# A change to a kernel

A Trainium2 kernel in raw Bass. Each change is traced through the code before it is run; then its result is given, and at the end why.

## The inputs

From the reference program:

~~~python
D_MODEL = 1024
BATCH = 1
SEQ = 512
DEPTH = 1
CHUNK = 64
QBLK = 128
A_QBLK = CHUNK
HEAD_DIM = 64
A_HEADS = 8
A_DIM = A_HEADS * HEAD_DIM
IDX_HEADS = 8
IDX_DIM = 64
TOPK_MAX = 256
B_HEADS = 8
B_DIM = B_HEADS * HEAD_DIM
C_HEADS = 4
C_HEAD_DIM = 128
C_DIM = C_HEADS * C_HEAD_DIM
N_MEM = 256
N_BRANCH = 3
D_FF = ((8 * D_MODEL // 3 + 255) // 256) * 256
REL_BUCKETS = 32
REL_MAX_DIST = 128
EPS = 1e-6
SPLIT_SIZES = (A_DIM, A_DIM, A_DIM, IDX_HEADS * IDX_DIM, IDX_DIM, IDX_HEADS,
               B_DIM, B_DIM, B_DIM, C_DIM, N_BRANCH * D_MODEL)
N_IN = sum(SPLIT_SIZES)
DEPTH_2 = 2
N_A = DEPTH_2 // 2
N_B = DEPTH_2 - N_A
PLE_DIM = 256
ROPE_THETA = 10000.0
A_HEADS_2 = 4
A_DQK = 128
A_DV = 256
A_QK = A_HEADS_2 * A_DQK
A_VW = A_HEADS_2 * A_DV
A_CONV = 4
A_CHUNK = 64
A_COLS = 2 * A_QK + 3 * A_VW + 2 * A_HEADS_2
B_KV_HEADS = 4
B_HD = 128
DILATED_GROUPS = ((128, 1), (512, 4), (2048, 16))
B_GROUPS = len(DILATED_GROUPS)
B_QW = B_GROUPS * B_KV_HEADS * B_HD
def setup_inputs(seed=0):
    out = dict(first_inputs(seed))
    for name, value in second_inputs(seed + 1).items():
        if name != "x":
            out[name + "_2"] = value
    return out
def setup_inputs(seed=0):
    import zlib
    import numpy as np
    out = dict(_drawn_inputs(seed))
    spreads = {}
    factors = {'b_gate': 8.0,
     'g_mem': 8.0,
     'g_mix_post': 3.319,
     'g_ffn_pre': 3.147,
     'g_ffn_post': 4.719,
     'hnorm_a_2': 3.598,
     'norm_kv_2': 8.0,
     'knorm_2': 8.0,
     'norm_b_2': 8.0,
     'qnorm_b_2': 8.0,
     'ple_norm_2': 7.307}
    for name, (base, spread) in spreads.items():
        noise = np.random.default_rng([zlib.crc32(name.encode()), seed]).standard_normal(out[name].shape)
        drawn = base * np.exp(spread * noise) if base else spread * noise
        out[name] = __import__('jax').numpy.asarray(drawn.astype(out[name].dtype))
    for name, factor in factors.items():
        out[name] = (out[name] * factor).astype(out[name].dtype)
    return out
~~~

## The kernel

This version passes the check below. Parts that the changes do not touch are left out, as marked.

~~~python
from contextlib import ExitStack
import math
import numpy as np
import concourse.bass as bass
from concourse import mybir
F32 = mybir.dt.float32
F32R = mybir.dt.float32r
ALU = mybir.AluOpType
ACT = mybir.ActivationFunctionType
AX_X = mybir.AxisListType.X
ds = bass.ds
P = 128
S = 512
# ... lines 14 to 16 left out
SLAB = 2048
# ... lines 18 to 30 left out
STAGES = [("mk", 2), ("mv", 2), ("cq", 2), ("ik", 1), ("iq", 2), ("aqk", 4), ("av", 2), ("bqk", 4),
          ("bv", 2), ("gate", 24), ("wout", 4), ("ffn_in", NF), ("ffn_out", NF // 2),
          ("gt2", 1), ("qk2", 4), ("v2", 4), ("o2", 4), ("z2", 4), ("wout2", 4), ("pp0", 1), ("pg0", 4),
          ("kv3", 4), ("q3", 6), ("z3", 2), ("wout3", 2), ("pp1", 1), ("pg1", 4)]
WHOLE = ("wout", "ffn_out", "pp0", "pp1")
SHARES = {"wout": (0, 1), "ffn_out": (0, 1), "pp0": (4, 4), "pp1": (4, 4), "gt2": (0, 1), "o2": (8, 0), "z2": (8, 8), "kv3": (2, 6), "q3": (0, 12), "pg0": (8, 0),
          "pg1": (8, 0), "wout2": (0, 8), "wout3": (0, 8)}
BASE, EV_A, EV_V, COUNT = {}, {}, {}, dict(STAGES)
# ... lines 39 to 41 left out
        BASE[name], EV_A[name], EV_V[name] = g, a, v
# ... lines 43 to 59 left out
SEAMS = {"ffnA": "ffn_in", "a2A": "gt2"}
# ... lines 61 to 76 left out
SQ = {n: i for i, n in enumerate(["ident", "ntri", "nones", "bmask", "mmask", "adm"])}
# ... lines 78 to 81 left out
def constants():
    p, f = np.arange(P)[:, None], np.arange(P)[None, :]
    sq = np.zeros((P, len(SQ), P), np.float32)
    sq[:, SQ["ident"]] = p == f
    sq[:, SQ["ntri"]] = -1.0 * (p >= f)
    sq[:, SQ["nones"]] = -1.0
    sq[:, SQ["bmask"]] = p < f
    sq[:, SQ["mmask"]] = np.where(p <= f, 0.0, NEG)
    sq[:, SQ["adm"]] = np.where((p < 64) & (f >= 64), FILL, 0.0)
# ... lines 91 to 105 left out
    return {"c_sq": sq.reshape(P, -1), "c_onehot": onehot, "c_rope": rope, "c_dil": dil}
# ... lines 107 to 129 left out
def over_slabs(eng, stage, body, first=0, count=None, unroll=2):
# ... lines 131 to 142 left out
def _program(nc, A, ctx):
# ... lines 144 to 149 left out
    def sem(name):
        return ctx.enter_context(nc.semaphore(name))
    resid = place("resid", 0, NT * D)
    R3 = resid[:].rearrange("p (t d) -> p t d", t=NT)
    raw = place("raw", 16, 2 * SLAB)
    w_hi = place("w_hi", 32, 2 * SLAB, F32R)
    w_lo = place("w_lo", 48, 2 * SLAB, F32R)
    h_hi = place("h_hi", 64, KD * S, F32R)
    h_lo = place("h_lo", 80, KD * S, F32R)
    sq = place("sq", 96, len(SQ) * P)
# ... lines 160 to 187 left out
    def const(name):
        return sq[:, SQ[name] * P:(SQ[name] + 1) * P]
# ... lines 190 to 232 left out
    convsig = [arena(f"convsig{a}", 69 + 2 * a, S) for a in range(2)]
    decay = [arena("decay0", 65, PACK), place("decay1", 99.5, PACK)]
    wts = [arena("wts0", 70, PACK), place("wts1", 85, PACK)]
    rows4 = [arena(n, 75 + 2 * i, S, parts=4) for i, n in enumerate(["i_row", "f_row", "nf_row", "a_row", "m_row", "em_row"])]
    i_row, f_row, nf_row, a_row, m_row, em_row = rows4
    m_all = [arena(f"m_all{h}", 75 + 2 * h, S) for h in range(3)] + [place("m_all3", 106.5, S)]
    y2_hi, y2_lo = arena("y2_hi", 0, KD * S, F32R), arena("y2_lo", 65, KD * S, F32R)
    ple_proj, ple_gate = arena("ple_proj", 33, ROW), arena("ple_gate", 49, ROW)
    p_rows = place("p_rows", 64, NT * 256)
    pT_hi, pT_lo = place("pT_hi", 68, 2 * S, F32R), place("pT_lo", 72, 2 * S, F32R)
    hk_hi, hk_lo = arena("hk_hi", 0, KD * S, F32R), arena("hk_lo", 16, KD * S, F32R)
    xs_b = arena("xs_b", 48, ROW)
    k3, v3 = arena("k3", 40, NT * HALF), arena("v3", 32, NT * HALF)
    k3T, z3T = arena("k3T", 24, 4 * S), arena("z3T", 40, 4 * S)
    q3 = [arena(f"q3{g}", 48 + 8 * g, NT * HALF) for g in range(3)]
    q3T = arena("q3T", 0, 12 * S)
    rope_gc, rope_gs = arena("rope_gc", 72, NT * P), arena("rope_gs", 74, NT * P)
    rope_u = [arena("rope_u0", 76, HALF), arena("rope_u1", 82, HALF)]
    rope_sq = arena("rope_sq", 84, NT * HALF)
    p_rows2 = arena("p_rows2", 78, NT * 256)
    pT2_hi, pT2_lo = arena("pT2_hi", 48, 2 * S, F32R), arena("pT2_lo", 52, 2 * S, F32R)
    prob3 = [arena(f"prob3{a}", 64 + 6 * a, 3 * S) for a in range(4)]
    prob3T = [place(f"prob3T{a}", 80 + 2 * a, S) for a in range(2)]
    prob_y = place("prob_y", 84, S)
    y3_hi, y3_lo = place("y3_hi", 64, 4 * S, F32R), place("y3_lo", 72, 4 * S, F32R)
    banks = ctx.enter_context(nc.psum_tensor("banks", [P, 8, 512], F32))
    flat = banks[:].rearrange("p b n -> p (b n)")
    scratch = nc.dram_tensor("bias_scratch", (8, SPAN), F32, kind="Internal")
    row_scratch = nc.dram_tensor("row_scratch", (4, S), F32, kind="Internal")
# ... lines 262 to 267 stand in the diff
    row_out, row_in = sem("stabiliser_row_out"), sem("stabiliser_rows_in")
    slab_in = [sem("slab_in0"), sem("slab_in1")]
    hi_made, lo_made, slab_used = sem("hi_made"), sem("lo_made"), sem("slab_used")
    ev_a, ev_v = sem("emptied_by_scalar"), sem("emptied_by_vector")
    raw_init = sem("raw_init")
    t_done, t_hi, t_lo = sem("transposed"), sem("transposed_hi"), sem("transposed_lo")
    n_sq, n_ms, n_rs, n_xs = sem("norm_sumsq"), sem("norm_meansq"), sem("norm_rstd"), sem("norm_scaled")
    n_xs_act = sem("norm_scaled_by_act")
    r_tile, r_cols, tile_done = sem("resid_tile_updated"), sem("resid_cols_updated"), sem("whole_tile_done")
    chain_v, chain_a = sem("vector_chain"), sem("scalar_chain")
    col_made, bias_mm, bias_row_made = sem("col_made"), sem("bias_mm"), sem("bias_row_made")
    x_mm, x_relu, x_acc = sem("index_mm"), sem("index_relu"), sem("index_acc")
    at_log, at_neg, at_exp, at_norm = sem("logits"), sem("logits_negated"), sem("exponents"), sem("probs")
    at_tr, at_trc, at_out, at_hi, at_lo = (sem(n) for n in ("probs_T", "probs_T_copied", "attn_out", "attn_hi", "attn_lo"))
    selected = sem("selected")
    sums_made, st_sl = sem("sums_constants"), sem("stick_sp_lo")
    at_y = sem("attn_bank_read")
    mask_made, offset_made = sem("masks_made"), sem("offset_made")
    st_z, st_ln, st_sp, st_r, st_a, st_am, st_pv, st_hi, st_lo = (sem(n) for n in (
        "stick_z", "stick_ln", "stick_sp", "stick_r", "stick_a", "stick_masked", "stick_pv", "stick_hi", "stick_lo"))
    cv, cv_sig = sem("conv_done"), sem("conv_sig")
    merge_step, ffn_step = sem("merge_step"), sem("ffn_step")
    lo_merged, lo_ffn, cv_mul = sem("merged_lo_made"), sem("ffn_lo_made"), sem("conv_first_silu")
    iw_T, iw_made = sem("index_weights_T"), sem("index_weights")
    m_abs, m_rows, m_colT, m_cols = (sem(n) for n in ("gate_rows_ln", "gate_rows", "gate_cols_T", "gate_cols"))
    m_s, m_e, m_em, m_w, m_out, m_h, m_ss, m_ms, m_rs, m_y = (sem(n) for n in (
        "mlstm_s", "mlstm_decay", "mlstm_masked", "mlstm_w", "mlstm_out", "mlstm_h", "mlstm_ss", "mlstm_ms", "mlstm_rs", "mlstm_y"))
    v1_ones = sem("v1_ones")
    rp_pow = sem("rope_k_pow")
    rp_sq, rp_ms, rp_rs, rp_done, rp_T, rp_Tc = (sem(n) for n in (
        "rope_squares", "rope_ms", "rope_rs", "rope_done", "rope_T", "rope_T_copied"))
    w_sum = sem("window_sums")
    iq_lo = sem("first_index_query_lo")
    seam_lo, rows_made = sem("seam_slab_lo_piece"), sem("projected_rows_gained")
    first_lo = sem("first_slabs_lo")
    out_done = sem("out_done")
    def slot_of(tensor, slot, words=SLAB):
        return tensor[:, slot * SLAB:slot * SLAB + words]
    def wait_tile(eng, stage, t, c=0):
# ... lines 307 to 312 left out
    LATER, FIRST = slice(512, PACK), slice(0, 512)
# ... lines 314 to 322 left out
    def _(sp):
        first = slot_of(raw, 0).rearrange("p (k c) -> p k c", k=KD)
        def first_slab(k0, n, loaded):
            sp.dma_start(first[:, k0:k0 + n], A["w_mem_kv"][k0 * P:(k0 + n) * P, 0:256].rearrange("(k p) c -> p k c", p=P)).then_inc(loaded, 16)
        sp.dma_start(sq[:, 0:P], A["c_sq"][:, 0:P]).then_inc(ld_ident, 16)
        first_slab(0, 4, first_rows)
        for t in range(2):
            sp.dma_start(mem_rows[:, t * D:(t + 1) * D], A["mem"][t * P:(t + 1) * P, :]).then_inc(ld_mem[t], 16)
        first_slab(4, 2, slab_in[0])
        first_slab(6, 2, slab_in[0])
        def load(stage, pieces, first=0, count=None, unroll=2):
            def body(i, s, j):
                g, slot, _ = at(BASE[stage], i, s, unroll)
                if BASE[stage] + s >= 2:
                    sp.wait_ge(lo_made, g - 1)
                for dst, src in pieces(slot, s, j):
                    sp.dma_start(dst, src).then_inc(slab_in[slot], 16)
            over_slabs(sp, stage, body, first, count, unroll)
        def columns(w, c0, rows=D, width=256):
            kt = rows // P
            def pieces(slot, s, j):
                dst = slot_of(raw, slot, kt * width).rearrange("p (k c) -> p k c", k=kt)
                src = w[:, ds(c0 + width * j, width)].rearrange("(k p) c -> p k c", p=P)
                return [(dst[:, q:q + kt // 2], src[:, q:q + kt // 2]) for q in (0, kt // 2)]
            return pieces
        def load_wide(stage, w):
            per = COUNT[stage] // WIDE[stage]
            for s in range(COUNT[stage]):
                g = BASE[stage] + s
                c, row = s // per, s % per * HALF
                dst = slot_of(raw, g % 2).rearrange("p (k c) -> p k c", k=4)
                sp.wait_ge(lo_made, g - 1)
                for q in (0, 2):
                    sp.dma_start(dst[:, q:q + 2], w[row + q * P:row + (q + 2) * P, HALF * c:HALF * (c + 1)].rearrange("(k p) c -> p k c", p=P)
                                 ).then_inc(slab_in[g % 2], 16)
        def full_rows(w):
            def pieces(slot, s, j):
                return [(slot_of(raw, slot)[:, q * D:(q + 1) * D], w[ds(256 * j + q * P, P), :]) for q in range(2)]
            return pieces
        def index_pieces(slot, s, j):
            dst = slot_of(raw, slot, KD * IK_W).rearrange("p (k c) -> p k c", k=KD)
            src = w_in[:, C_IK:C_IK + IK_W].rearrange("(k p) c -> p k c", p=P)
            return [(dst[:, q:q + 4], src[:, q:q + 4]) for q in (0, 4)]
        load("mk", columns(A["w_mem_kv"], 0), 1, 1)
        for row, v in ((40, A["norm_b_2"]), (48, A["ple_norm_2"][0]), (56, A["ple_norm_2"][1]), (V_BGATE, A["b_gate"])):
            sp.dma_start(vec_rows[row:row + v.shape[0] // P, :], v.rearrange("(k p) -> k p", p=P)).then_inc(ld_vec, 16)
        for t in (0, 2):
# ... lines 370 to 376 stand in the diff
        load("iq", columns(w_in, C_IQ))
        load("aqk", columns(w_in, C_AQ))
        load("av", columns(w_in, C_AV))
        load("bqk", columns(w_in, C_BQ))
        load("bv", columns(w_in, C_BV))
        with sp.Fori(0, KD // 2) as i:
            for s in range(6):
                g, slot, _ = at(BASE["gate"], i, s, 6)
                branch, col0 = s % 3, (2 * i + s // 3) * P
                up = A[("w_up_a", "w_up_b", "w_up_c")[branch]]
                sp.wait_ge(lo_made, g - 1)
                sp.dma_start(slot_of(raw, slot, KD * P).rearrange("p (k c) -> p k c", k=KD),
                             w_in[:, ds(C_GATE + branch * D + col0, P)].rearrange("(k p) c -> p k c", p=P)).then_inc(slab_in[slot], 16)
                sp.dma_start(slot_of(raw, slot, 12 * P)[:, KD * P:].rearrange("p (k c) -> p k c", k=4),
                             up[:, ds(col0, P)].rearrange("(k p) c -> p k c", p=P)).then_inc(slab_in[slot], 16)
        load("wout", full_rows(A["w_out"]))
        def ffn_pieces(slot, s, j):
            dst = slot_of(raw, slot).rearrange("p (b k c) -> p b k c", b=2, k=KD)
            return [(dst[:, b], A["w_ffn_in"][:, ds(b * D_FF + j * P, P)].rearrange("(k p) c -> p k c", p=P)) for b in range(2)]
        load("ffn_in", ffn_pieces)
        load("ffn_out", full_rows(A["w_ffn_out"]))
        def gate_pieces(slot, s, j):
            dst = slot_of(raw, slot, KD * P).rearrange("p (k c) -> p k c", k=KD)
            return [(dst[:, :, 32 * b:32 * b + 4], A["w_in_a_2"][:, 4096 + 4 * b:4100 + 4 * b].rearrange("(k p) c -> p k c", p=P))
                    for b in range(2)]
        load("gt2", gate_pieces)
        load("qk2", columns(A["w_in_a_2"], 0))
        load_wide("v2", A["w_in_a_2"][:, 1024:2048])
# ... lines 405 to 415 left out
        for c in range(2):
            for t in range(NT):
                sp.wait_ge(r_cols, 8 + 4 * c + t + 1)
                sp.dma_start(A["out"][t * P:(t + 1) * P, HALF * c:HALF * (c + 1)], R3[:, t, HALF * c:HALF * (c + 1)]).then_inc(out_done, 16)
        sp.wait_ge(out_done, 128)
    @block.gpsimd
    def _(pool):
        pool.memset(half_neg[:], -0.5).then_inc(raw_init, 1)
        def split_lo(g0, g1):
            def one(g, slot):
                pool.wait_ge(hi_made, g + 1)
                pool.tensor_tensor(slot_of(w_lo, slot), slot_of(raw, slot), slot_of(w_hi, slot).bitcast(F32),
                                   ALU.subtract).then_inc(lo_made, 1)
# ... lines 429 to 438 left out
        def lo_quarter(g, quarter, piece_made=None):
            c = slice((g % 2) * SLAB + quarter * SLAB // 4, (g % 2) * SLAB + (quarter + 1) * SLAB // 4)
            if g < BASE["cq"] and quarter < 2:
                pool.wait_ge(first_half_hi, g + 1)
            else:
                pool.wait_ge(hi_made, g + 1)
            ins = pool.tensor_tensor(w_lo[:, c], raw[:, c], w_hi[:, c].bitcast(F32), ALU.subtract)
            if quarter == 3:
                ins.then_inc(lo_made, 1)
            elif piece_made is not None:
                ins.then_inc(piece_made, 1)
        roots = [0]
        def root(norm, width=NT, first=0):
            c = slice(NT * NORMS[norm] + first, NT * NORMS[norm] + first + width)
            roots[0] += 1
            pool.wait_ge(n_ms, roots[0])
            pool.tensor_tensor(rstd[:, c], meansq[:, c], half_neg[:, 0:width], ALU.pow).then_inc(n_rs, 1)
        def roots_and_pieces(post, pre, first, second):
            root(post, 1, 0)
            root(post, 1, 1)
            root(pre, 1, 0)
            root(pre, 1, 1)
            pool.wait_ge(n_xs, SCALED[pre + "A"] + 2)
            first(0)
            first(1)
            root(post, 1, 2)
            first(2)
            first(3)
            second(0)
# ... lines 468 to 474 stand in the diff
                ins = pool.affine_select(out=part, in_=part, pattern=[[0, 2], [1, P]], compare_op=ALU.is_gt if strict else ALU.is_ge,
                                         fill=0.0, base=0, channel_multiplier=-1)
            ins.then_inc(done, 1)
        pool.wait_ge(raw_init, 1)
        for g in range(BASE["mk"], BASE["cq"] + 1):
            for quarter in range(4):
                lo_quarter(g, quarter, first_lo)
                if (g, quarter) == (BASE["mk"] + 1, 3):
                    root("mem", 2)
                if (g, quarter) == (BASE["mv"], 3):
                    root("x")
        split_lo(BASE["cq"] + 1, BASE["ik"])
        pool.wait_ge(hi_made, BASE["ik"] + 1)
        w = KD * IK_W
        pool.tensor_tensor(slot_of(w_lo, BASE["ik"] % 2, w), slot_of(raw, BASE["ik"] % 2, w), slot_of(w_hi, BASE["ik"] % 2, w).bitcast(F32),
                           ALU.subtract).then_inc(lo_made, 1)
        for g in range(BASE["iq"], BASE["aqk"] + 2):
            for quarter in range(4):
                lo_quarter(g, quarter, iq_lo if g == BASE["iq"] else None)
        split_lo(BASE["aqk"] + 2, BASE["bqk"] + 1)
        pool.wait_ge(mask_made, 1)
        pool.wait_ge(ld_bias, 16)
        for u in range(32):
            h, t = head_and_tile(u)
            n = (t + 1) * P
            if u >= 2:
                pool.wait_ge(at_neg, 16 + u - 1)
            pool.tensor_tensor(offset[u % 2][:, 0:n], bias[:, h * S:(h + 1) * S][:, 0:n][:, ::-1], masks[:, ROW_AT[t]:ROW_AT[t] + n],
# ... lines 503 to 512 left out
        def ffn_piece(s):
            return lambda n: lo_quarter(BASE["ffn_in"] + s, (0, 2, 1, 3)[n], seam_lo)
        def gate_row_piece(n):
            if n < 2:
                g = BASE["gt2"]
                c = slice((g % 2) * SLAB + n * SLAB // 4, (g % 2) * SLAB + (n + 1) * SLAB // 4)
                pool.wait_ge(hi_made, g + 1)
                pool.tensor_tensor(w_lo[:, c], raw[:, c], w_hi[:, c].bitcast(F32), ALU.subtract).then_inc(lo_made if n else seam_lo, 1)
        split_lo(BASE["gate"] + 2, BASE["ffn_in"])
        roots_and_pieces("post", "ffn", ffn_piece(0), ffn_piece(1))
        for quarter in range(4):
            lo_quarter(BASE["ffn_in"] + 2, quarter, seam_lo)
        split_lo(BASE["ffn_in"] + 3, BASE["gt2"])
        roots_and_pieces("fpost", "a2", gate_row_piece, lambda n: lo_quarter(BASE["qk2"], n, seam_lo))
        for quarter in range(4):
            lo_quarter(BASE["qk2"] + 1, quarter, seam_lo)
        split_lo(BASE["qk2"] + 2, BASE["wout2"] + 1)
# ... lines 530 to 577 left out
    def _(pe):
# ... lines 579 to 584 left out
        def transposes(name, rows, tiles, tok_tiles=NT, first=0, first_tile=0):
            scaled = SCALED.get(name)
            for k in range(first, first + tiles):
# ... lines 588 to 595 left out
                if name in SEAMS and k == 3:
                    second = name == "a2A"
                    pe.wait_ge(rows_made, 3 * second + 3)
                    pe.wait_ge(n_sq, squares_no("fpost" if second else "post", 2, False))
# ... lines 600 to 606 left out
        def wait_slab(stage, i, s, j, unroll=2, whole=True):
# ... lines 608 to 613 left out
            if whole:
                pe.wait_ge(lo_made, g + 1)
# ... lines 616 to 632 left out
        def in_quarters(stage, s, ready=None):
            g = BASE[stage] + s
            def both(k):
# ... lines 636 to 639 left out
                elif k == 6:
                    pe.wait_ge(lo_made, g + 1)
            return both
        def gemm_T(stage, x_hi, x_lo, kt=KD, tok=S, first=0, count=None, after=None, whole=True):
            def body(i, s, j, ready=None):
                slot = wait_slab(stage, i, s, j, whole=whole or ready is None)
                hi = slot_of(w_hi, slot).rearrange("p (k c) -> p k c", k=kt)
                lo = slot_of(w_lo, slot).rearrange("p (k c) -> p k c", k=kt)
# ... lines 648 to 655 left out
        def gemm_wide(stage, c, x_hi, x_lo, half, kt=KD, ready=None, bank_free=None, between=None, after_tile=None):
            per = kt // 4
            for s in range(per):
                g = BASE[stage] + per * c + s
                pe.wait_ge(lo_made, g + 1)
                hi, lo = (slot_of(w, g % 2).rearrange("p (k c) -> p k c", k=4) for w in (w_hi, w_lo))
                if s and between is not None:
                    between()
                for t in range(NT):
                    if s == 0 and bank_free is not None:
                        bank_free(t)
                    for k in range(4 * s, 4 * s + 4):
                        if t == 0 and ready is not None:
                            ready(k)
                        at_ = slice(k * S + t * P, k * S + (t + 1) * P)
# ... lines 671 to 679 left out
        def gemm_rows(stage, x_hi, x_lo, kt=KD, tok=S, width=256, first=0, count=None, after=None, between=None, whole=True, begun=0):
            def body(i, s, j, ready=None):
                slot = wait_slab(stage, i, s, j, whole=whole or ready is None)
                hi = slot_of(w_hi, slot, kt * width).rearrange("p (k c) -> p k c", k=kt)
                lo = slot_of(w_lo, slot, kt * width).rearrange("p (k c) -> p k c", k=kt)
                tiles = tok // P
                order = [(t, k) for t in range(tiles) for k in range(kt)] if tok == S else [(t, k) for k in range(kt) for t in range(tiles)]
                for t, k in order[begun:]:
                    b, c = divmod(t, tiles // 2)
                    if between is not None and (t, k) == (1, 0):
                        between()
                    at_ = slice(k * tok + t * P, k * tok + (t + 1) * P)
                    if t == 0 and ready is not None:
                        ready(k)
                    ins = mm3(banks[:, 2 * slot + b, c * width:(c + 1) * width], x_hi[:, at_], x_lo[:, at_],
                              hi[:, k, :], lo[:, k, :], k == 0, k == kt - 1)
                ins.then_inc(slab_used, 1)
            slabs_after(after, stage, body, first, count)
        pe.wait_ge(ld_onehot, 32)
        mm(banks[0:8, 2, 0:512], rel_sb[:], onehot[:, 0:512], True, True)
        mm(banks[0:8, 3, 0:SPAN - 512], rel_sb[:], onehot[:, 512:SPAN], True, True).then_inc(bias_mm, 1)
        pe.wait_ge(ld_ident, 16)
        pe.wait_ge(ld_vec0, 64)
        pe.transpose(banks[:, 7, 0:32], vec_rows[0:32, :], const("ident")[0:32, 0:32]).then_inc(col_made, 1)
        pe.wait_ge(col_made, 2)
        pe.wait_ge(bias_row_made, 1)
        for t in range(2):
            pe.wait_ge(ld_mem[t], 16)
        transposes("mem", rows_of(mem_rows), 6, 2)
        def mem_rows_ready(k):
            pe.wait_ge(t_lo, TR["mem"] + k + 1)
            if k < 2:
                transposes("mem", rows_of(mem_rows), 1, 2, k + 6)
        gemm_T("mk", memT_hi, memT_lo, tok=N_MEM, count=1, whole=False, after=in_quarters("mk", 0, mem_rows_ready))
        pe.wait_ge(ld_vec, 16 * (N_VEC - 4))
# ... lines 715 to 721 stand in the diff
            if k == 6:
                pe.wait_ge(mk_scaled, 1)
                pe.wait_ge(col_made, 4)
                transposes("x", rows_of(xs), 4)
        gemm_rows("mv", memT_hi, memT_lo, tok=N_MEM, first=1, count=1, whole=False, after=in_quarters("mv", 1, first_rows_of_x))
        transposes("x", rows_of(xs), 4, first=4)
        gemm_T("cq", h_hi, h_lo, whole=False, after=in_quarters("cq", 0, lambda k: pe.wait_ge(t_lo, TR["x"] + k + 1)))
        def attn_logits(u, make):
            if u >= 2:
                pe.wait_ge(at_neg, u - 1)
            make(u).then_inc(at_log, 1)
        def attn_transposes(u, src, ntiles):
            pe.wait_ge(at_norm, u + 1)
            if u >= 1:
                pe.wait_ge(at_trc, u)
            for kt in range(ntiles):
                ins = pe.transpose(banks[:, 6, kt * P:(kt + 1) * P], src[:, kt * P:(kt + 1) * P], const("ident"))
            ins.then_inc(at_tr, 1)
        def products_beside(beside, step):
            for stage, s, b, k in in_step(beside, step):
                slot = (BASE[stage] + s) % 2
                in_pieces = (stage, s) == ("iq", 0)
                if b == k == 0:
                    wait_slab(stage, 0, s, s, whole=not in_pieces)
                if in_pieces and b == 0 and k in (0, 2, 4):
                    pe.wait_ge(iq_lo, k // 2 + 1)
                if in_pieces and b == 0 and k == 6:
                    pe.wait_ge(lo_made, BASE["iq"] + 1)
                hi, lo = (slot_of(w, slot).rearrange("p (k c) -> p k c", k=KD) for w in (w_hi, w_lo))
# ... lines 751 to 755 left out
        hi, lo = (slot_of(w, slot, KD * IK_W).rearrange("p (k c) -> p k c", k=KD) for w in (w_hi, w_lo))
# ... lines 757 to 764 left out
        for step in range(16 + LAG_OUT):
# ... lines 766 to 789 left out
            for j, pair, t in score_pairs(step):
# ... lines 791 to 794 left out
                for b in range(2):
                    rows = slice(64 * b, 64 * b + 64)
# ... lines 797 to 804 left out
        def pair_logits(n):
            pe.wait_ge(at_neg, U_A + n)
            for m in (n, n + 1):
                h, t = head_and_tile(m)
                rows = slice(64 * (m % 2), 64 * (m % 2) + 64)
# ... lines 810 to 827 left out
        def first_rows_of_bv(k0, k1):
            slot = wait_slab("bv", 0, 0, 0)
            hi, lo = (slot_of(w, slot).rearrange("p (k c) -> p k c", k=KD) for w in (w_hi, w_lo))
# ... lines 831 to 843 left out
        def gate_weights(slot):
            return (slot_of(w, slot, 12 * P).rearrange("p (k c) -> p k c", k=12) for w in (w_hi, w_lo))
# ... lines 846 to 861 left out
        def stick_z_mm(h, tiles):
            rows = slice(64 * (h % 2), 64 * (h % 2) + 64)
# ... lines 864 to 930 left out
        def gemm_whole(stage, x_hi, x_lo, ready=None, ahead_of_last=None):
# ... lines 932 to 937 left out
            for s, products in turns:
                slot = (BASE[stage] + s) % 2
                pe.wait_ge(lo_made, BASE[stage] + s + 1)
                hi, lo = (slot_of(w, slot).rearrange("p (q d) -> p q d", q=2) for w in (w_hi, w_lo))
                for q, t in products:
# ... lines 943 to 951 left out
                    at_ = slice(k * S + t * P, k * S + (t + 1) * P)
                    for half in range(2):
                        c = slice(half * 512, half * 512 + 512)
# ... lines 955 to 960 left out
        def pieces_in(stage, s, first_piece, at_products):
            def ready(b, k):
                if (b, k) in at_products:
                    n = at_products.index((b, k))
                    if n < len(at_products) - 1:
                        pe.wait_ge(seam_lo, first_piece + n)
                    else:
                        pe.wait_ge(lo_made, BASE[stage] + s + 1)
            return ready
        def by_halves(name, slabs):
            for half, t0 in (("A", 0), ("B", 2)):
# ... lines 972 to 974 left out
                c = slice(t0 * P, (t0 + 2) * P)
                for n, (bank, blocks, weights_of, made) in enumerate(slabs):
                    for b, k in [(b, k) for k0 in (0, 4) for b in range(blocks) for k in range(k0, k0 + 4)]:
# ... lines 978 to 983 left out
                        at_ = slice(k * S + c.start, k * S + c.stop)
                        ins = mm3(banks[:, bank + b, c], weights_of(w_hi, b, k), weights_of(w_lo, b, k), h_hi[:, at_], h_lo[:, at_],
# ... lines 986 to 988 left out
        gemm_whole("wout", merged_hi, merged_lo, lambda k: pe.wait_ge(lo_merged, k + 1))
        def ffn_weights(slot):
            return lambda w, b, k: slot_of(w, slot).rearrange("p (b k c) -> p b k c", b=2, k=KD)[:, b, k]
        def body_ffn(i, s, j, ready=None):
            slot = wait_slab("ffn_in", i, s, j, whole=ready is None)
            for b in range(2):
                hi, lo = (slot_of(w, slot).rearrange("p (b k c) -> p b k c", b=2, k=KD) for w in (w_hi, w_lo))
# ... lines 996 to 1001 left out
        slots = [(BASE["ffn_in"] + s) % 2 for s in range(2)]
        in_turn = [(0, 0), (1, 0), (0, 4), (1, 4)]
        by_halves("ffn", [(2 * slots[s], 2, ffn_weights(slots[s]), pieces_in("ffn_in", s, 3 * s + 1, in_turn)) for s in range(2)])
        body_ffn(0, 2, 2, pieces_in("ffn_in", 2, 7, [(0, 0), (0, 4), (1, 0), (1, 4)]))
        over_slabs(pe, "ffn_in", body_ffn, 3, NF - 3)
# ... lines 1007 to 1009 left out
        def qk_weights(w, b, k):
            return slot_of(w, BASE["qk2"] % 2)[:, k * 256 + b * P:k * 256 + (b + 1) * P]
        by_halves("a2", [(2 * (BASE["gt2"] % 2), 1, gate_row_weights, pieces_in("gt2", 0, 10, [(0, 0), (0, 4)])),
                         (2 * (BASE["qk2"] % 2), 2, qk_weights, pieces_in("qk2", 0, 11, [(0, 0), (0, 2), (0, 4), (0, 6)]))])
        qk_pieces = pieces_in("qk2", 1, 14, [(0, 0), (0, 2), (0, 4), (0, 6)])
        gemm_T("qk2", h_hi, h_lo, first=1, count=3, after=lambda k: qk_pieces(0, k), whole=False)
# ... lines 1016 to 1118 left out
        for s in range(COUNT["z3"]):
            g = BASE["z3"] + s
            pe.wait_ge(lo_made, g + 1)
            hi, lo = (slot_of(w, g % 2).rearrange("p (k c) -> p k c", k=KD) for w in (w_hi, w_lo))
# ... lines 1123 to 1142 left out
        out_hi, out_lo = (slot_of(w, g % 2).rearrange("p (k c) -> p k c", k=4) for w in (w_hi, w_lo))
        def head_products(k, tiles):
            pe.wait_ge(lo_made, g + 1)
            pe.wait_ge(at_lo, 8 + k + 1)
            for t in tiles:
                at_ = slice(k * S + t * P, k * S + (t + 1) * P)
# ... lines 1149 to 1186 left out
    def _(act):
# ... lines 1188 to 1191 left out
        for rows, v in ((slice(V_CONV, V_CONV + 16), A["conv_a_2"][0:2]), (slice(V_CONV + 16, V_HEAD), A["conv_a_2"][2:4])):
# ... lines 1193 to 1199 left out
        def split_hi(i, stage, s, unroll=2):
# ... lines 1201 to 1203 left out
            words = {BASE["ik"]: KD * IK_W, BASE["gt2"]: KD * P}.get(BASE[stage] + s + 1, SLAB)
# ... lines 1205 to 1207 left out
            act.activation(slot_of(w_hi, slot, words), slot_of(raw, slot, words), ACT.Copy).then_inc(hi_made, 1)
        def each_slab(stage, empty, first=0, count=None, unroll=2, split_first=True):
# ... lines 1210 to 1251 left out
        def split_group(stage, c, split_first=True):
# ... lines 1253 to 1262 left out
        def half_hi(name, gain, first, tiles):
            c = slice(0, 256) if name[-1] == "A" else slice(256, 512)
# ... lines 1265 to 1284 left out
        def first_halves(stage, s):
            g = BASE[stage] + s
            at_ = (g % 2) * SLAB
# ... lines 1288 to 1293 left out
            act.activation(w_hi[:, at_:at_ + SLAB // 2], raw[:, at_:at_ + SLAB // 2], ACT.Copy).then_inc(first_half_hi, 1)
            if g:
                act.activation(w_hi[:, at_ + SLAB // 2:at_ + SLAB], raw[:, at_ + SLAB // 2:at_ + SLAB], ACT.Copy).then_inc(hi_made, 1)
# ... lines 1297 to 1300 left out
        act.activation(w_hi[:, SLAB // 2:SLAB], raw[:, SLAB // 2:SLAB], ACT.Copy).then_inc(hi_made, 1)
# ... lines 1302 to 1475 left out
        each_slab("wout", None, 0, COUNT["wout"] - 1)
        projection_squares("wout", "post", "ffn", "ffn", lambda: split_hi(0, "wout", COUNT["wout"] - 1), lambda: split_hi(0, "ffn_in", 0))
        act.wait_ge(ev_v, EV_V["ffn_in"])
        act.dma_start(gain_row[:], A["g_ffn_post"].partition_broadcast(P)).then_inc(ld_gain, 16)
        def ffn_gate(i, s, j, slot):
            act.wait_ge(ev_v, EV_V["ffn_in"] + j)
            act.activation(ff_sig[:], banks[:, 2 * slot, :], ACT.Sigmoid).then_inc(ev_a, 1)
        act.preload_act_table_set("sigmoid_and_others")
        for s in range(2):
            act.wait_ge(slab_used, BASE["ffn_in"] + s + 1)
            ffn_gate(0, s, s, (BASE["ffn_in"] + s) % 2)
            if s == 0:
                split_hi(0, "ffn_in", 1)
        each_slab("ffn_in", ffn_gate, 2, NF - 2)
# ... lines 1490 to 1499 left out
        act.wait_ge(slab_used, BASE["qk2"])
        split_hi(0, "qk2", 0)
# ... lines 1502 to 1505 left out
        for s in range(COUNT["qk2"]):
            if s + 1 < COUNT["qk2"]:
                split_hi(0, "qk2", s + 1)
            else:
                split_hi(0, "v2", 0)
            conv_sigmoid(0, s, s, (BASE["qk2"] + s) % 2)
# ... lines 1512 to 1677 left out
    def _(dve):
# ... lines 1679 to 1683 left out
        def each_slab(stage, empty, first=0, count=None):
# ... lines 1685 to 1710 left out
        def mean_squares(norm, tiles=NT, first=0):
            m = NORMS[norm]
            c = slice(NT * m + first, NT * m + first + tiles)
# ... lines 1714 to 1726 left out
        def half_lo(name, gain, first, tiles):
            c = slice(0, 256) if name[-1] == "A" else slice(256, 512)
            for k in range(first, tiles):
                at_ = slice(k * S + c.start, k * S + c.stop)
                dve.wait_ge(t_hi, TR[name] + k + 1)
                dve.scalar_tensor_tensor(out=h_lo[:, at_], in0=banks[:, transposed_bank(name, k), c], scalar=col[:, gain + k:gain + k + 1],
                                         in1=h_hi[:, at_].bitcast(F32), op0=ALU.mult, op1=ALU.subtract).then_inc(t_lo, 1)
        def transposed_lo(name, tiles, gain, hi, lo, tok=S, first=0):
            for k in range(first, tiles):
# ... lines 1736 to 1738 left out
                dve.scalar_tensor_tensor(out=lo[:, k * tok:(k + 1) * tok], in0=banks[:, transposed_bank(name, k), 0:tok], scalar=scale,
                                         in1=hi[:, k * tok:(k + 1) * tok].bitcast(F32), op0=ALU.mult, op1=ALU.subtract).then_inc(t_lo, 1)
# ... lines 1741 to 1745 left out
        def output_lo(count, bank, hi, lo, k):
            dve.wait_ge(at_hi, count)
            dve.tensor_tensor(lo[:, k * S:(k + 1) * S], bank, hi[:, k * S:(k + 1) * S].bitcast(F32), ALU.subtract).then_inc(at_lo, 1)
# ... lines 1749 to 1789 left out
                    r, w = relu[:, at_ * S:at_ * S + (t + 1) * P], iw[:, 8 * t + h:8 * t + h + 1]
                    dve.wait_ge(x_relu, 2 * j + b + 1)
                    if h == 0:
                        dve.wait_ge(iw_made, 1)
                        dve.tensor_scalar(score_row(t), r, w, None, ALU.mult).then_inc(x_acc, 1)
                    else:
                        dve.wait_ge(x_acc, 2 * j + 1 if b else 2 * j - 4)
                        dve.scalar_tensor_tensor(out=score_row(t), in0=r, scalar=w, in1=score_row(t), op0=ALU.mult, op1=ALU.add).then_inc(x_acc, 1)
        each_slab("ik", index_weights)
        empty_c = {("iq", 0): to_T(iqT), ("iq", 1): to_T(iqT), ("aqk", 0): to_T(aqkT, scale=0.125)}
        for step in range(16 + LAG_OUT):
            index_sums(step - 2)
            if step < 16:
                u = U_C + step
                dve.wait_ge(at_log, u + 1)
                if u >= 4:
                    dve.wait_ge(at_tr, u - 3)
                dve.tensor_scalar(prob[u % 4][:, 0:N_MEM], banks[:, 4 + u % 2, 0:N_MEM], -scale_c, None, ALU.mult, ALU.min,
                                  accum_out=negmax[:, word_of(u):word_of(u) + 1]).then_inc(at_neg, 1)
            if 1 <= step <= 16:
                normalise(U_C + step - 1, prob[(U_C + step - 1) % 4], N_MEM)
            if (step - LAG_OUT) % 4 == 3 and step >= LAG_OUT:
                h = (step - LAG_OUT) // 4
                output_lo(h + 1, banks[:, 7, :], yc_hi, yc_lo, h)
            beside(BESIDE_C, step, empty_c)
            if step == 2:
                dve.wait_ge(iw_T, 1)
                dve.tensor_copy(iw[:], banks[:, 7, 0:32]).then_inc(iw_made, 1)
# ... lines 1818 to 1823 stand in the diff
            diag = masks[:, ROW_AT[t] + t * P:ROW_AT[t] + (t + 1) * P]
            ins = dve.tensor_tensor(diag, diag, const("adm"), ALU.add)
        link(ins)
        dve.tensor_copy(masks[:, 0:P], const("adm"))
        dve.wait_ge(bias_out, 16)
        n_select = 2 * (NT - 1) * TOPK // 8
        def select(n):
            rnd, phase, t = n // 6, n // 3 % 2, 1 + n % 3
            c = slice(ROW_AT[t], ROW_AT[t] + (t + 1) * P)
            src, eight = (work if rnd else masks)[:, c], top8[:, 8 * (t - 1):8 * t]
            if n >= 3:
                dve.wait_ge(selected, n - 2)
            if phase == 0:
                dve.max(out=eight, in_=src).then_inc(selected, 1)
            else:
                dve.match_replace(out=work[:, c], in_to_replace=eight, in_values=src, imm_value=TAKEN).then_inc(selected, 1)
        n_now = 0
        to_empty = [("aqk", s, to_T(aqkT, scale=0.125 if s < 2 else 1.0)) for s in range(1, 4)] + [("av", s, to_rows(av, HALF)) for s in range(2)]
        share = -(-n_select // len(to_empty))
        for n, (stage, s, empty) in enumerate(to_empty):
            while n_now < min(n_select, share * (n + 1)):
                select(n_now)
                n_now += 1
            if n_now == n_select:
                dve.wait_ge(selected, n_select)
                for t in range(1, NT):
                    ins = dve.tensor_scalar(score_row(t), work[:, ROW_AT[t]:ROW_AT[t] + (t + 1) * P], TAKEN, NEG, ALU.not_equal, ALU.mult)
                ins.then_inc(mask_made, 1)
# ... lines 1852 to 1871 left out
        dve.tensor_copy(sums_r[:], sq[:, SQ["ntri"] * P:(SQ["ntri"] + 2) * P]).then_inc(sums_made, 1)
        for step in range(8 + 2):
            for n, c in enumerate((LATER, FIRST)) if step < 8 else ():
# ... lines 1875 to 1892 left out
                dve.tensor_tensor(sp_lo[:, c], sp_raw[:, c], sp_hi[:, c].bitcast(F32), ALU.subtract).then_inc(st_sl, 1)
# ... lines 1894 to 1896 left out
            if step >= 3 and step % 2 == 1:
                pair = (step - 3) // 2
                dve.wait_ge(st_hi, pair + 1)
                dve.tensor_tensor(yb_lo[:, pair * S:(pair + 1) * S], banks[:, pair % 2, :], yb_hi[:, pair * S:(pair + 1) * S].bitcast(F32),
                                  ALU.subtract).then_inc(st_lo, 1)
        with dve.Fori(0, KD // 2) as i:
            for s in range(6):
# ... lines 1904 to 1912 left out
                if branch == 2:
                    hi, lo = merged_hi[:, ds(ft * S, S)], merged_lo[:, ds(ft * S, S)]
                    dve.tensor_copy(hi, summed[:]).then_inc(merge_step, 1)
                    dve.wait_ge(merge_step, 3 * ft + 3)
                    dve.tensor_tensor(lo, summed[:], hi.bitcast(F32), ALU.subtract).then_inc(lo_merged, 1)
                    dve.wait_ge(lo_merged, ft + 1)
        def projection(stage, post, pre, gains_loaded, tiles_before, name):
            dve.wait_ge(ld_gain, gains_loaded)
            rows_before = 3 * (stage == "ffn_out")
            roots = {}
            def post_mean(t):
                dve.wait_ge(n_sq, squares_no(post, t, False))
                roots[post, t] = mean_squares(post, 1, t)
            def pre_mean(t, tiles=1):
                dve.wait_ge(n_sq, squares_no(post, t + tiles - 1, True))
                roots[pre, t] = mean_squares(pre, tiles, t)
            def gained(t):
                for half in range(2):
                    ins = dve.tensor_tensor(rows_out[:, t * D + 512 * half:t * D + 512 * half + 512], banks[:, 2 * t + half, :],
                                            gain_row[:, 512 * half:512 * half + 512], ALU.mult)
                ins.then_inc(rows_made if t < NT - 1 else ev_v, 1)
            def added(t):
                if t < NT - 1:
                    dve.wait_ge(rows_made, rows_before + t + 1)
                else:
                    dve.wait_ge(ev_v, EV_V[stage] + 1)
                dve.wait_ge(n_rs, roots[post, t])
                dve.scalar_tensor_tensor(out=R3[:, t], in0=rows_out[:, t * D:(t + 1) * D], scalar=root_of(post, t), in1=R3[:, t],
                                         op0=ALU.mult, op1=ALU.add).then_inc(r_tile, 1)
            def scaled(t, root_tile):
# ... lines 1943 to 1948 stand in the diff
                gained(t)
                added(t)
            pre_mean(0)
            scaled(0, 0)
            pre_mean(1)
            post_mean(2)
            scaled(1, 1)
            gained(2)
            half_lo(name + "A", gain, 0, 4)
            added(2)
            half_lo(name + "A", gain, 4, KD)
# ... lines 1960 to 1965 stand in the diff
        projection("wout", "post", "ffn", 16, 0, "ffn")
        def ffn_product(i, s, j, slot):
            dve.wait_ge(ev_a, EV_A["ffn_in"] + j + 1)
            dve.tensor_tensor(ff_prod[:], ff_sig[:], banks[:, 2 * slot, :], ALU.mult).then_inc(ffn_step, 1)
            dve.wait_ge(ffn_step, 2 * j + 1)
            dve.tensor_tensor(ff_prod[:], ff_prod[:], banks[:, 2 * slot + 1, :], ALU.mult).then_inc(ev_v, 1)
            dve.wait_ge(ev_v, EV_V["ffn_in"] + j + 1)
            hi, lo = f_hi[:, ds(j * S, S)], f_lo[:, ds(j * S, S)]
            dve.tensor_copy(hi, ff_prod[:]).then_inc(ffn_step, 1)
            dve.wait_ge(ffn_step, 2 * j + 2)
            dve.tensor_tensor(lo, ff_prod[:], hi.bitcast(F32), ALU.subtract).then_inc(lo_ffn, 1)
            dve.wait_ge(lo_ffn, j + 1)
        each_slab("ffn_in", ffn_product)
        projection("ffn_out", "fpost", "a2", 32, NT, "a2")
        dve.memset(v1[:].rearrange("p (n c) -> p n c", c=V1W)[:, :, 256:257], 1.0).then_inc(v1_ones, 1)
        dve.wait_ge(slab_used, BASE["gt2"] + 1)
        dve.wait_ge(ld_gates, 32)
        gt_bank = banks[:, 2 * (BASE["gt2"] % 2), :]
        dve.tensor_copy(f_row[:], gt_bank[32:36, :])
        dve.tensor_scalar(i_row[:], gt_bank[0:4, :], gate_bias[0:4, 0:1], None, ALU.add).then_inc(ev_v, 1)
        dve.wait_ge(ev_v, EV_V["qk2"])
        dve.tensor_scalar(f_row[:], f_row[:], gate_bias[0:4, 1:2], None, ALU.add).then_inc(m_rows, 1)
        for s in range(COUNT["qk2"]):
            slot = (BASE["qk2"] + s) % 2
            dve.wait_ge(slab_used, BASE["qk2"] + s + 1)
            for b in range(2):
                f, bank, acc = 2 * s + b, banks[:, 2 * slot + b, :], conv[b]
                tap = lambda j: col[:, V_CONV + KD * j + f:V_CONV + KD * j + f + 1]
# ... lines 1994 to 2000 left out
            for b in range(2):
# ... lines 2002 to 2004 left out
                else:
                    dve.wait_ge(ev_a, EV_A["qk2"] + s + 1)
# ... lines 2007 to 2009 left out
            dve.wait_ge(ev_v, EV_V["qk2"] + s + 1)
# ... lines 2011 to 2016 left out
        dve.tensor_tensor(em_row[:], f_row[:], m_row[:], ALU.subtract).then_inc(m_rows, 1)
# ... lines 2018 to 2039 left out
        for step in range(4 + 2):
            if 1 <= step < 4:
                head_weights(step)
            if step >= 2:
                h = step - 2
                dve.wait_ge(m_ss, h + 1)
                c = slice(4 * h, 4 * h + 4)
# ... lines 2047 to 2049 left out
            if 1 <= step <= 4:
# ... lines 2051 to 2057 left out
                for t in range(NT):
                    i4 = slice(4 * t + h, 4 * t + h + 1)
# ... lines 2060 to 2062 left out
            if step >= 2:
                h = step - 2
                dve.wait_ge(m_rs, h + 1)
                for t in range(NT):
                    c = slice(t * D + h * 256, t * D + (h + 1) * 256)
# ... lines 2068 to 2072 left out
        def gated_addition(out_stage, g_name, gate_stage, plain_stage):
# ... lines 2074 to 2088 left out
            for j in range(2 * NT):
                t, c = j % NT, slice(512 * (j // NT), 512 * (j // NT) + 512)
# ... lines 2091 to 2180 left out
        for step in range(16 + LAG_OUT):
# ... lines 2182 to 2188 left out
            if (step - LAG_OUT) % 4 == 3 and step >= LAG_OUT:
# ... lines 2190 to 2195 left out
                dve.tensor_tensor(lo, y, hi.bitcast(F32), ALU.subtract).then_inc(at_lo, 1)
# ... lines 2197 to 2228 left out
~~~

## The check

Each version is built for the chip and then run in the instruction-level simulator with its race detector on. The run must end, and the outputs must be finite and agree with the reference within bounds. A version can fail by a data race, a semaphore race, a deadlock, NaN or inf, wrong values, a read of memory that it has not written, or a refusal by the build. The simulator fills memory that was never written with NaN and refuses most reads of bytes that still belong to an earlier tile.

## Change 1, to the kernel above

~~~diff
--- before.py
+++ after.py
@@ -262,6 +262,7 @@
     ld_vec, ld_const, ld_ident, ld_vec0 = sem("ld_vec"), sem("ld_const"), sem("ld_identity"), sem("ld_first_vec")
     first_rows, first_half_hi = sem("first_rows_loaded"), sem("first_halves_hi")
     root_diag_made, root_row, mk_scaled = sem("root_diagonal_made"), sem("root_row_made"), sem("mk_scaled")
+    ld_ones = sem("ld_ones")
     ld_x, ld_mem = [sem("ld_x0"), sem("ld_x1")], [sem("ld_mem0"), sem("ld_mem1")]
     ld_onehot, bias_out, ld_bias, ld_gain, ld_p = (sem(n) for n in ("ld_onehot", "bias_out", "ld_bias", "ld_gain", "ld_p"))
     ld_gates, ld_late = sem("ld_gates"), sem("ld_late")
@@ -370,7 +371,8 @@
             sp.dma_start(R3[:, t:t + 2], A["x"][t * P:(t + 2) * P, :].rearrange("(t p) d -> p t d", p=P)).then_inc(ld_x[t // 2], 16)
             if t == 0:
                 load("mv", columns(A["w_mem_kv"], HALF), 0, 1)
-        sp.dma_start(sq[:, P:], A["c_sq"][:, P:]).then_inc(ld_const, 16)
+                sp.dma_start(sq[:, P:3 * P], A["c_sq"][:, P:3 * P]).then_inc(ld_ones, 16)
+        sp.dma_start(sq[:, 3 * P:], A["c_sq"][:, 3 * P:]).then_inc(ld_const, 16)
         load("mv", columns(A["w_mem_kv"], HALF), 1, 1)
         load("cq", columns(w_in, C_CQ))
         load("ik", index_pieces)
@@ -468,7 +470,6 @@
             second(1)
             root(post, 1, 3)
             second(2)
-            second(3)
             root(pre, 2, 2)
         def keep_causal(buf, done, strict):
             for part in diagonals(buf):
@@ -715,7 +716,7 @@
         pe.transpose(banks[:, 7, 0:P], vec_rows[:], const("ident")).then_inc(col_made, 1)
         gemm_T("mk", memT_hi, memT_lo, tok=N_MEM, first=1, count=1, whole=False, after=in_quarters("mk", 1))
         pe.wait_ge(root_diag_made, 1)
-        pe.wait_ge(ld_const, 16)
+        pe.wait_ge(ld_ones, 16)
         mm(banks[:, 4, 0:N_MEM], const("nones"), root_diag[:], True, True).then_inc(root_row, 1)
         gemm_rows("mv", memT_hi, memT_lo, tok=N_MEM, first=0, count=1, whole=False, after=in_quarters("mv", 0))
         def first_rows_of_x(k):
@@ -1818,6 +1819,7 @@
         for step in (14, 15):
             index_sums(step + LAG_OUT)
         beside(BESIDE_C, 16 + LAG_OUT, empty_c)
+        dve.wait_ge(ld_ones, 16)
         dve.wait_ge(ld_const, 16)
         dve.wait_ge(x_acc, 24)
         for t in range(1, NT):
@@ -1943,6 +1945,10 @@
                 dve.wait_ge(r_tile, tiles_before + t + 1)
                 dve.wait_ge(n_rs, roots[pre, root_tile])
                 dve.tensor_scalar(xs[:, t * D:(t + 1) * D], R3[:, t], root_of(pre, t), None, ALU.mult).then_inc(n_xs, 1)
+            def last_quarter(g):
+                c = slice((g % 2) * SLAB + 3 * SLAB // 4, (g % 2 + 1) * SLAB)
+                dve.wait_ge(hi_made, g + 1)
+                dve.tensor_tensor(w_lo[:, c], raw[:, c], w_hi[:, c].bitcast(F32), ALU.subtract).then_inc(lo_made, 1)
             gain = V_GAIN[pre]
             for t in range(2):
                 post_mean(t)
@@ -1960,6 +1966,7 @@
             post_mean(3)
             gained(3)
             added(3)
+            last_quarter(BASE["ffn_in"] + 1 if stage == "wout" else BASE["qk2"])
             pre_mean(2, 2)
             scaled(2, 2)
             half_lo(name + "B", gain, 0, KD)
~~~

### Trace

1. The hunks, in order.
 - Semaphores: adds `ld_ones`.
 - SP, constants: the load of `sq[:, P:]` becomes two DMAs, `sq[:, P:3 * P]` (ntri, nones) on `ld_ones` and `sq[:, 3 * P:]` on `ld_const`. The first is issued inside `if t == 0`, before the second pair of `x` tiles.
 - Pool, `roots_and_pieces`: drops `second(3)`.
 - PE: the wait before the `nones` product becomes `ld_ones`.
 - DVE, masks: adds a wait on `ld_ones` before the one on `ld_const`.
 - DVE, `projection`: defines `last_quarter(g)`, which reads `raw` and `w_hi`, writes `w_lo` and increments `lo_made`.
 - DVE: calls it after `added(3)` with `BASE["ffn_in"] + 1` or `BASE["qk2"]`.

2. Constants. `SQ` orders ident, ntri, nones, bmask, mmask, adm, so columns P to 3P hold exactly ntri and nones. PE reads `const("nones")` after `pe.wait_ge(ld_ones, 16)`. One DMA brings the full 16, so the bytes have landed. DVE reads adm after `ld_const`, and ntri/nones for `sums_r` later on a queue that has passed both waits. Each DMA owns its semaphore, so no count mixes. The readers of bmask lie in left-out lines. The printed reads are covered.

3. Is the new DVE instruction legal? Both inputs and the output are SBUF tensors starting at partition 0, 512 words each, with F32 inputs and an F32R output. `output_lo` already does the same subtraction on DVE. The quadrants match, so the hang that the Trainium skill describes for two SBUF inputs starting in different quadrants does not arise.

4. Slab numbers. Summing `STAGES` from 0 gives mk 0, mv 2, cq 4, ik 6, iq 7, aqk 9, av 13, bqk 15, bv 19, gate 21, wout 45, ffn_in 49. D_FF is 2816, so NF is 22 if it counts 128-column tiles; then ffn_out is 71, gt2 82 and qk2 83. `lo_made` reaches g + 1 when slab g is finished. At the first seam the moved quarter belongs to slab 50, slot 0, words 1536 to 2048. At the second it belongs to slab 83, slot 1.

5. Does every quarter still get written once? For slab 50, `ffn_piece(1)` maps n = 0, 1, 2 to quarters 0, 2, 1 on Pool, and DVE writes quarter 3. For slab 83 Pool writes quarters 0, 1, 2 and DVE writes 3. The removed quarter 3 carried `lo_made`, not `seam_lo`, so the `seam_lo` numbering keeps its counts (4, 5, 6 for slab 50). Coverage holds.

6. Can the increments of `lo_made` from two engines cross? Pool's increment for slab 49 comes in `first(3)`, before `root(post, 1, 3)` on Pool. DVE passes `dve.wait_ge(n_rs, roots[post, t])` in `added(3)` before `last_quarter`. Each Q7 core works through instructions in order and an instruction completes only when all eight have finished, so `n_rs` at that value implies that slab 49's increment has fired. In the other direction, Pool's next increment is slab 51's, which needs `hi_made` 52. Slot 1 of `w_hi` still serves slab 49, whose half B products need `scaled(2, 2)`, which in turn needs root(pre, 2, 2). PE also waits for `lo_made` 51 in half A. The increments keep their order.

7. Does anything wait in a circle? DVE waits for `hi_made` 51, which ACT raises at `split_hi(0, "ffn_in", 0)`; Pool needs the same value for `second(0)`, before the root that DVE already awaited. So the wait adds no new dependence. The root order post0, post1, pre0, pre1, post2, post3, pre2 matches DVE's calls. No deadlock appears.

8. PE's reads of `w_lo` for slab 50: `pieces_in` waits `seam_lo` 4, 5, 6 for the three Pool pieces and `lo_made` 51 for the last. PE therefore sees all four quarters regardless of which engine finishes first.

9. Who else uses `lo_made` 51? SP does: `sp.wait_ge(lo_made, g - 1)` for slab g = 52 asks for 51, then DMAs over slot 0 of `raw`. That single count used to mean that all four quarters had been read, because quarter 3 was Pool's last piece. Does it still?
 Pool now runs `second(1)`, `root(post, 1, 3)`, `second(2)`, `root(pre, 2, 2)`. DVE is released into `added(3)` by `root(post, 1, 3)`, then runs `last_quarter(50)`, which waits only for `hi_made` 51. Nothing makes it wait for `second(2)`, which is issued after that root and subtracts quarter 1, words 512 to 1023 of slot 0.

10. Could another line order `second(2)` before slab 52's load? Candidates: `seam_lo` 6 is awaited by PE, not SP. `root(pre, 2, 2)` follows `second(2)`, but DVE awaits it in `scaled(2, 2)`, after the increment. SP's earlier load of slab 51 needs only `lo_made` 50. `slab_used` gates the write of `w_hi`, not the raw load. No printed wait on SP's path reaches back to `second(2)`.
 So slab 52's first DMA (b = 0, words 0 to 1023) writes bytes that Pool's subtraction reads, with no ordering between them. DVE's row update and quarter, plus the DMA's fixed cost, probably leave Pool time to finish, so values may stay right. The missing order remains whatever the timing.

11. Second seam: DVE's `last_quarter(83)` lifts `lo_made` to 84, which admits the load of slab 85 (qk2 + 2) into slot 1. Pool's `second(2)` for slab 83 reads quarter 2, words 1024 to 1535, and again stands after `root(post, 1, 3)`. The second DMA of `columns` covers words 1024 to 2047. The same gap occurs here.

12. Weighing. The constants split, the operands, the coverage, the counter order and PE's reads all close. The unclosed point is that `lo_made` now vouches for Pool reads that DVE has never observed. It is met first at slab 52's load against Pool's read of slab 50's quarter 1, and again at slab 85. The forecast is a data race on `raw`, reported by the race detector; values would most likely agree if nothing checked ordering.

Verdict before the run: it fails with a data race (chance of passing: 14 in 100).

### Result

The version failed with a data race.

~~~text
RaceCondition: Single-core race (core 0)
WRITE(raw_50) without proper synchronization with prior op READ(raw_50) which is Pool instruction #161, but this WRITE is only synchronized with Pool instructions through #160. The current op is SDMA packets on HWDGE queue of SP (qSPDynamicHW) engines 0,1,2,3,4,5,6,7,8,9,10,11,12,13,14,15 (#116 on engine 0).
Prior Instruction I-981 :  PL TensorTensor wait:S[hi_made]>=51 out=[dt.float32r@w_lo_52_set+512:[[4096, 128], [1, 512]]] in=[dt.float32@raw_50_set+512:[[4096, 128], [1, 512]], dt.float32@w_hi_51_set+512:[[4096, 128], [1, 512]]] op=AluOpType.subtract  update:S[seam_slab_lo_piece]++1
Current Instruction I-470 :  SP DMACopy out=[dt.float32@raw_50_set:[[4096, 128], [128, 8], [1, 128]], R64[SP_bcreg0_lo:SP_bcreg0_hi]] in=[dt.float32@in_w_ffn_in_set:R[SP_tmp_468][[5632, 128], [720896, 8], [1, 128]], R64[SP_bcreg0_lo:SP_bcreg0_hi]] queue=qSPDynamicHW mode=Copy oob_is_err=True cce_op=AluOpType.bypass single_packet=False ant_dge_precooked=True  update:S[slab_in0]+=16
~~~

## Trying a fix

Steps 9 to 11 found it. Pool #161 (I-981, `seam_lo` piece at `w_lo_52_set+512`) is `second(2)` of slab 50; SP's I-470 is slab 52's load, ordered only through #160. DVE must await `seam_lo` 6 before raising `lo_made`, and 13 at the second seam.

~~~diff
--- before.py
+++ after.py
@@ -1946,5 +1946,6 @@
                 dve.wait_ge(n_rs, roots[pre, root_tile])
                 dve.tensor_scalar(xs[:, t * D:(t + 1) * D], R3[:, t], root_of(pre, t), None, ALU.mult).then_inc(n_xs, 1)
-            def last_quarter(g):
+            def last_quarter(g, pieces):
+                dve.wait_ge(seam_lo, pieces)
                 c = slice((g % 2) * SLAB + 3 * SLAB // 4, (g % 2 + 1) * SLAB)
                 dve.wait_ge(hi_made, g + 1)
@@ -1967,5 +1968,5 @@
             gained(3)
             added(3)
-            last_quarter(BASE["ffn_in"] + 1 if stage == "wout" else BASE["qk2"])
+            last_quarter(*((BASE["ffn_in"] + 1, 6) if stage == "wout" else (BASE["qk2"], 13)))
             pre_mean(2, 2)
             scaled(2, 2)
~~~

`lo_made` 51 and 84 now follow all three Pool reads, so SP's loads of slabs 52 and 85 are ordered behind them. Pool reaches `second(2)` after the root that DVE already awaited and before `root(pre, 2, 2)`, so no circle forms. Later `seam_lo` increments follow the counted ones on Pool. The counts are 3 + 3 and 10 + 3. A hidden fault in the left-out readers of the split constants is the main remaining risk. Chance of passing: 88 in 100.

The patched version passed the check.

The pass confirms that the added waits close the reported race and that `seam_lo` 6 and 13 cause no deadlock; the patched version was not run on a chip. It cures the fault and keeps the moved quarter, but gives up the overlap of `last_quarter` with Pool's `second(2)`. "DVE must await" is too strong: issuing `second(2)` before `root(post, 1, 3)` would supply the order too. No run tested the wait for 13 alone.

## Why change 1 failed

The code decides the case: a count that alone frees a buffer must cover every reader. Before the change Pool raised it itself, with its last piece, behind its own other reads. The Trainium skill's overview calls unsynchronised concurrent access a real hazard. A chip could form a wrong low part if Pool ran late; DVE's work and DMA latency make that unlikely (not run).

The trace in hindsight. The forecast was right, by the real cause. Steps 9 and 10 decided it: they name the pair of the message. Step 3's precedent is loose, since the printed call of `output_lo` takes its first input from a PSUM bank, not from SBUF.

Step 11's second gap was not reached by the failing run; the patched version waits there too. Step 6 stands for the patched version, which kept the two-engine `lo_made` increments and passed. Step 7 argued about the `hi_made` wait, which the patched version keeps beside the new one on `seam_lo`; the pass shows that the pair does not deadlock. Step 2 left open the readers of the constants in left-out lines; the pass reports nothing against them. Step 12's guess that values would agree stays not run.

To carry over. When the last piece of a job moves to another engine together with the increment that frees the buffer, check that every remaining read on the old engine is still ordered before the buffer's next write, through a wait of the new incrementer or by another path. It is not enough that the incrementer waits for the data it reads itself.
